# A change to a kernel

A Trainium2 kernel in raw Bass. Each change is traced through the code before it is run; then its result is given, and at the end why.

## The inputs

From the reference program:

~~~python
D_MODEL = 1024
BATCH = 1
SEQ = 512
DEPTH = 1
D_MIX = D_MODEL
CONV_CH = D_MIX // 2
CONV_WIDTH = 31
FOX_HEADS = 8
FOX_HEAD_DIM = 64
FOX_WIDTH = FOX_HEADS * FOX_HEAD_DIM
Q_BLOCK = 128
N_MEM = 256
MEM_HEADS = 4
MEM_HEAD_DIM = 128
MEM_INNER = MEM_HEADS * MEM_HEAD_DIM
D_FF = 4 * D_MODEL
EPS = 1e-6
NEG_INF = -1e30
IN_COLS = 2 * CONV_CH + 3 * FOX_WIDTH + FOX_HEADS
DEPTH_2 = 2
N_MIXERS = 2
N_MLA_LAYERS = (DEPTH_2 + 1) // N_MIXERS
N_HYENA_LAYERS = DEPTH_2 // N_MIXERS
MLA_HEADS = 8
QK_NOPE_DIM = 128
QK_ROPE_DIM = 64
V_HEAD_DIM = 128
Q_LORA_RANK = 384
KV_LORA_RANK = 256
MLA_IN_DIM = Q_LORA_RANK + KV_LORA_RANK + QK_ROPE_DIM
ROPE_THETA = 10000.0
HYENA_ORDER = 2
HYENA_EMB_DIM = 33
HYENA_FILTER_WIDTH = 64
HYENA_FAST_DECAY = 0.3
HYENA_SLOW_DECAY = 1.5
HYENA_TARGET = 1e-2
SHORT_CONV_WIDTH = 3
D_FF_2 = 2816
FFN_CONV_WIDTH = 3
NORM_EPS = 1e-5
RMS_EPS = 1e-6
DEEPNORM_ALPHA = (2.0 * DEPTH_2) ** 0.25
DEEPNORM_BETA = (8.0 * DEPTH_2) ** -0.25
def setup_inputs(seed=0):
    out = dict(first_inputs(seed))
    for name, value in second_inputs(seed + 1).items():
        if name != "x":
            out[name + "_2"] = value
    return out
def setup_inputs(seed=0):
    import zlib
    import numpy as np
    out = dict(_drawn_inputs(seed))
    spreads = {}
    factors = {'mla_g_q_2': 8.0,
     'mla_g_kv_2': 8.0,
     'hy_freq_2': 4.566,
     'hy_d_bias_2': 4.884,
     'ln1_b_2': 2.675}
    for name, (base, spread) in spreads.items():
        noise = np.random.default_rng([zlib.crc32(name.encode()), seed]).standard_normal(out[name].shape)
        drawn = base * np.exp(spread * noise) if base else spread * noise
        out[name] = __import__('jax').numpy.asarray(drawn.astype(out[name].dtype))
    for name, factor in factors.items():
        out[name] = (out[name] * factor).astype(out[name].dtype)
    return out
~~~

## The kernel

This version passes the check below. Parts that the changes do not touch are left out, as marked.

~~~python
from contextlib import ExitStack
import numpy as np
import concourse.bass as bass
from concourse import mybir
F = mybir.dt.float32
R = mybir.dt.float32r
I32 = mybir.dt.int32
ALU = mybir.AluOpType
ACT = mybir.ActivationFunctionType
AX = mybir.AxisListType.X
S = 512
D = 1024
# ... lines 13 to 26 left out
PCOLS = [("g_mix_pre", 8), ("g_mix_post", 8), ("g_mem_pre", 8), ("g_mem_post", 8), ("g_memkv", 8),
         ("g_mlp_pre", 8), ("g_mlp_post", 8), ("conv_w", 124), ("conv_b", 4), ("cln_g", 4), ("cln_b", 4),
         ("g_q", 3), ("g_kv", 2), ("w_short", 72), ("d_bias", 16), ("ffn_conv0", 132), ("ffn_conv1", 132),
         ("ln1_g0", 8), ("ln1_b0", 8), ("ln2_g0", 8), ("ln2_b0", 8),
         ("ln1_g1", 8), ("ln1_b1", 8), ("ln2_g1", 8), ("ln2_b1", 8), ("b_forget", 8),
# ... lines 32 to 57 left out
POOL_LOW = (2, 4, 6)
# ... lines 59 to 67 left out
    def then_inc(self, sem, n):
        return self
QUIET = Quiet()
class Values:
# ... lines 72 to 75 left out
    def up(self, sem, *names, by=1):
        n = self.count[id(sem)] = self.count.get(id(sem), 0) + by
# ... lines 78 to 80 left out
    def now(self, sem):
        return sem, self.count.get(id(sem), 0)
    def at(self, *name):
        if not self.final:
            return None, 0
        return self.value[name]
class Lane:
    def __init__(self, eng):
        self.eng, self.passed = eng, {}
    def wait_ge(self, sem, value):
        if self.eng is None or self.passed.get(id(sem), 0) >= value:
            return
        self.eng.wait_ge(sem, value)
        self.passed[id(sem)] = value
# ... lines 95 to 106 left out
    def act(self, out, src, fn, scale=1.0, bias=0.0, total=None):
        if self.eng is None:
            return QUIET
        if total is not None:
            return self.eng.activation(out, src, fn, bias=bias, scale=scale, accum_out=total)
        if fn == ACT.Copy:
            return self.eng.activation(out, src, fn, scale=scale)
        return self.eng.activation(out, src, fn, scale=scale, bias=bias)
    def copy(self, out, src, scale=1.0):
        return self.act(out, src, ACT.Copy, scale)
    def tt(self, out, a, b, op):
        return QUIET if self.eng is None else self.eng.tensor_tensor(out, a, b, op)
    def ts(self, out, a, s1, s2, o1, o2=None):
        if self.eng is None:
            return QUIET
        if s2 is None:
            return self.eng.tensor_scalar(out, a, s1, None, o1)
        return self.eng.tensor_scalar(out, a, s1, s2, o1, o2)
    def stt(self, out, a, s, b, o1, o2):
        if self.eng is None:
            return QUIET
        return self.eng.scalar_tensor_tensor(out=out, in0=a, scalar=s, in1=b, op0=o1, op1=o2)
    def low(self, out, src, high):
        return self.tt(out, src, high.bitcast(F), ALU.subtract)
# ... lines 131 to 142 left out
        self.n, self.order, self.slot, self.before = n, [], {}, {}
# ... lines 144 to 146 left out
        self.before[name] = self.order[k - self.n] if k >= self.n else None
# ... lines 148 to 192 left out
def build(nc, t):
    es = ExitStack()
    BASE = 16512
    def sb(name, kb, shape, dt=F):
# ... lines 197 to 199 left out
    with es:
        psum = [es.enter_context(nc.psum_tensor(f"ps{i}", [128, 512], F)) for i in range(8)]
        acc, act_tile, dve_tile, pool_tile = sem("acc"), sem("act_tile"), sem("dve_tile"), sem("pool_tile")
# ... lines 203 to 214 left out
        up, at, now = V.up, V.at, V.now
        ring = temporaries()
        bank_of, earlier = {}, {}
        X = sb("X", 0, [128, 8, 512])
# ... lines 219 to 247 left out
        HH = sb("HH", A, [128, 8, 512], R)
        HL = sb("HL", A + 16, [128, 8, 512], R)
# ... lines 250 to 293 left out
        CQH = sb("CQH", A + 32, [128, 3, 512], R)
        CQL = sb("CQL", A + 38, [128, 3, 512], R)
        CVH = sb("CVH", A + 44, [128, 2, 512], R)
        CVL = sb("CVL", A + 48, [128, 2, 512], R)
# ... lines 298 to 329 left out
        def par(name, i=0, p=slice(0, 128)):
            c = POFF[name] + i
            return PAR[p, c:c + 1]
        def place(n):
            return W3[n] if n in THIRD else (WH[n % 2], WL[n % 2])
        def bank(*group):
            return psum[bank_of[group]]
# ... lines 337 to 361 left out
        def tensor_program(pe):
# ... lines 363 to 479 left out
            def feat(k):
                return HH[:, k, :], HL[:, k, :]
# ... lines 482 to 530 left out
            for k in range(8):
                pe.wait_ge(*at("hn", 0, k))
# ... lines 533 to 549 left out
            gemm("ag", CH["win_ag"][0:2], 8, 2, feat, lambda k: ("hn", 0, k), between=turn_f)
# ... lines 551 to 556 left out
            gemm("ag", CH["win_ag"][2:4], 8, 2, feat, lambda k: ("hn", 0, k), base=4, head=False)
            vb = [open_bank("v", b) for b in range(4)]
            for c, n in enumerate(CH["win_v"]):
                wh, wl = chunk(n)
                for b in range(4):
                    for k in range(4):
                        kk = 4 * c + k
                        ins = pe.mm3(vb[b][:], HH[:, kk, blk(b)], HL[:, kk, blk(b)], wh[:, 512 * k:512 * k + 512],
# ... lines 565 to 672 left out
            def mem_q(n):
# ... lines 674 to 676 left out
                for k in range(8):
                    col = (2 * k + n % 2) * 128
                    pe.wait_ge(*at("hn", 1, k))
# ... lines 680 to 709 left out
            for k in range(8):
                for n in range(2):
                    col = (2 * k + n) * 128
                    pe.wait_ge(*at("hn", 1, k))
# ... lines 714 to 739 left out
            gemm("up", CH["w_up"], 8, 2, feat, lambda k: ("hn", 2, k), after_up)
# ... lines 741 to 774 left out
            gemm("mi", CH["mla_in"], 8, 2, feat, lambda k: ("hn", 3, k), within=within_in)
# ... lines 776 to 861 left out
            def after_deep(d, n):
                if n == 1:
                    total("cen", d, ap=X[:, 0, :], need=("dx", d, 0), hold=d % 2 == 0)
                for k in ({4: (0,), 5: (1, 2), 6: (3, 4), 7: (5, 6)} if d % 2 else {4: (0, 1), 5: (2, 3)}).get(n, ()):
# ... lines 866 to 881 left out
            def scaled(d, c):
                spread("rstd", d, c, slot=20 + 2 * (c or 0), nb=4 if c is None else 2)
# ... lines 884 to 911 left out
            def ffn(l):
                gemm(("fu", l), CH[f"up2_{l}"], 8, 2, feat, lambda k: ("hn", 4 if l == 0 else 6, k),
# ... lines 914 to 933 left out
            gemm("hy", CH["hy_in"], 8, 2, feat, lambda k: ("hn", 5, k), after_hy)
# ... lines 935 to 990 left out
        def scalar_program(act):
# ... lines 992 to 1001 left out
            def out(*names):
                return up(act_tile, *names)
            def high(dst, src, name, scale=1.0):
                act.copy(dst, src, scale).then_inc(*out((*name, "hi")))
# ... lines 1006 to 1060 left out
            def x_high(k):
# ... lines 1062 to 1064 left out
                act.act(HH[:, k, :], X[:, k, :], ACT.Identity, par("g_mix_pre", k)).then_inc(*out(("hn", 0, k, "hi")))
# ... lines 1066 to 1124 left out
            act.copy(NHI[:], CHI[:].bitcast(F), -1.0).then_inc(*out(("nhi",)))
            act.wait_ge(*at("cum_"))
            act.copy(NLO[:], CLO[:].bitcast(F), -1.0).then_inc(*out(("nlo",)))
# ... lines 1128 to 1132 left out
            for b in range(4):
                act.wait_ge(*at("v", b))
                act.wait_ge(*at("inv", "xs"))
                act.act(VH[:, b, :], bank("v", b)[:], ACT.Identity, SM[:, 4 + b:5 + b]).then_inc(*out(("vv", b, "hi")))
# ... lines 1137 to 1162 left out
            def fox_norm(h):
                for i in range(4):
# ... lines 1165 to 1167 left out
                    act.act(p, p, ACT.Identity, SM[:, s:s + 1]).then_inc(*out(("pn", h, i)))
# ... lines 1169 to 1191 left out
            for h in range(8):
# ... lines 1193 to 1201 left out
                if h == 7:
                    for j in range(4):
# ... lines 1204 to 1207 left out
                        high(HH[:, j, :], CO[:, j, :], ("cat", j))
# ... lines 1209 to 1236 left out
            def post(s, Y, g2, *need):
                for k in range(8):
# ... lines 1239 to 1241 left out
                    if k and g2 is None:
                        high(HH[:, k, :], X[:, k, :], ("hn", s, k))
                    elif k:
                        act.act(HH[:, k, :], X[:, k, :], ACT.Identity, par(g2, k)).then_inc(*out(("hn", s, k, "hi")))
# ... lines 1246 to 1274 left out
            def mem_norm(h):
                for i in range(2):
                    s, p = 32 * (h % 2) + 168 + i, PM[h % 2][:, i, :]
                    act.wait_ge(*at("rcp", "ms_", h))
                    act.act(p, p, ACT.Identity, SM[:, s:s + 1]).then_inc(*out(("mp", h, i)))
# ... lines 1280 to 1337 left out
            for c, n in enumerate(CH["w_up"]):
# ... lines 1339 to 1342 left out
                for k in {13: (0,), 14: (1, 2)}.get(c, ()):
# ... lines 1344 to 1418 left out
            def mla_exp(h):
# ... lines 1420 to 1422 left out
                for i in range(4):
                    s = 32 * (h % 2) + 168 + i
                    act.wait_ge(*at("rcp", "ls", h))
                    act.act(PA[:, i, :], PA[:, i, :], ACT.Identity, SM[:, s:s + 1]).then_inc(*out(("lp", h, i)))
# ... lines 1427 to 1432 left out
            def mla_out(h):
                act.wait_ge(*at("lo", h))
                high(HH[:, h, :], bank("lo", h)[:], ("lom", h))
            mla_k(0)
            rotated(0)
            mla_exp(0)
            mla_v(0)
            for p in range(4):
                mla_turned(2 * p)
                mla_exp(2 * p + 1)
                mla_out(2 * p)
                if p < 3:
                    nope(p + 1)
                    query(p + 1)
                    mla_k(p + 1)
                    rotated(p + 1)
                mla_turned(2 * p + 1)
                if p < 3:
                    mla_exp(2 * p + 2)
                mla_out(2 * p + 1)
                if p < 3:
                    mla_v(p + 1)
            def deep_square(d, k, c=None):
                p = tokens(c)
                act.wait_ge(*at("cx", d, k, *piece(c)))
                act.wait_ge(*at("tf", *ring.before["dc", d, k]))
                act.act(tmp("dc", d, k)[:, p], X[:, k, p], ACT.Square, ROOT_D).then_inc(*out(("dcq", d, k, *piece(c))))
            def deep(d, n):
                for k in {3: (0,), 4: (1, 2), 5: (3, 4), 6: (5, 6) if d % 2 else (5,), 7: (7,) if d % 2 else ()}.get(n, ()):
                    deep_square(d, k)
            def deep_root(d, c):
                v = SM[:, 24:28] if c is None else SM[:, 24 + 2 * c:26 + 2 * c]
                act.wait_ge(*at("var", d, c))
                act.act(v, v, ACT.Sqrt, 1.0, par("eps5")).then_inc(*out(("sd", d, c)))
            def deep_norm(d):
                b = ("ln1_b0", "", "ln1_b1")[d]
                deep_square(d, 6, 0)
                deep_square(d, 7, 0)
                deep_square(d, 6, 1)
                deep_root(d, 0)
                deep_square(d, 7, 1)
                for c in range(2):
                    p = tokens(c)
                    for k in range(1 - c, 8):
                        act.wait_ge(*at("xn", d, k, *piece(c)))
                        act.act(HH[:, k, p], X[:, k, p], ACT.Identity, 1.0, par(b, k)).then_inc(
                            *out(("hn", 4 + d, k, "hi", *piece(c))))
                        if k in POOL_LOW:
                            act.act(X[:, k, p], X[:, k, p], ACT.Identity, 1.0, par(b, k)).then_inc(
                                *out(("x1", d, k, *piece(c))))
# ... lines 1483 to 1489 stand in the diff
                g, b = ("ln2_g0", "ln2_b0") if d == 1 else ("ln2_g1", "ln2_b1")
                deep_root(d, None)
                if not split:
                    act.wait_ge(*at("mu", d, None))
                    act.copy(RS[:], bank("mu", d, None)[:]).then_inc(*out(("mus",)))
                    act.wait_ge(*at("rstd", d, None))
                    act.copy(DG[:], bank("rstd", d, None)[:]).then_inc(*out(("rstds",)))
                for k in range(8):
                    act.wait_ge(*at("xn", d, k))
# ... lines 1499 to 1507 stand in the diff
                    for i in (2 * c, 2 * c + 1):
                        act.wait_ge(*at(("fu", l), i))
                        if i >= 4:
                            act.wait_ge(*at("pad", l, i - 4))
                        else:
                            act.wait_ge(*at("pads", l))
                        act.copy(PADB[i % 4][:, 1:513], bank(("fu", l), i)[:]).then_inc(
                            *out(("padded", l, i), ("free", ("fu", l), i)))
                        if i % 2:
                            act.wait_ge(*at("conv", l, i))
                            o = tmp("fu", l, i)[:]
                            act.act(o, o, ACT.Silu).then_inc(*out(("gate", l, i)))
                            if i in (35, 37, 39):
                                down_high(("fd", l), (i - 35) // 2)
                            if 3 <= i < 11:
                                for k in (i - 3, i - 2):
                                    if k not in POOL_LOW:
                                        deep_shift(2 * l, k)
                roots_next()
                act.wait_ge(*at("pad", l, 43))
                down(("fd", l), CH[f"down2_{l}"], 22, lambda m: deep(2 * l + 1, m))
                deep_norm_whole(2 * l + 1, l == 0)
            roots_next()
            for c, n in enumerate(CH["mla_o"]):
                weights(n + 1)
                deep(0, 2 * c)
                deep(0, 2 * c + 1)
            act.wait_ge(*at("lo", 7))
            weights(CH["mla_o"][-1] + 2)
            deep_norm(0)
            ffn(0)
            def z_high(o, j):
                act.wait_ge(*at("tz", o, j))
                if o == 1:
                    act.wait_ge(*at("yh", 0, 7))
                p3 = bank("tz", o, j)[:].rearrange("p (a c) -> p a c", a=4)
                high(ZH[o][:, :, blk(j)], p3, ("zh", o, j))
            for c, n in enumerate(CH["hy_in"]):
                weights(n + 1)
                for i in (2 * c, 2 * c + 1):
# ... lines 1548 to 1553 stand in the diff
                act.wait_ge(*at("yf", o, k, 0))
                act.wait_ge(*at("yf", o, k, 1))
                if k >= 4:
                    act.wait_ge(*at("y_used", o, k - 4))
                elif k == 0:
                    act.wait_ge(*at(*(("zi", 0, 7) if o else ("hy", 23))))
                else:
                    act.wait_ge(*at("zf", o, 3, 1, 1))
                high(YH[o][k % 4][:], YF[o][:, k, :], ("yh", o, k))
            def hy_high(k):
                act.wait_ge(*at("z2", 1, k))
                act.wait_ge(*at("yh", 1, 7))
                act.copy(HYH[:, k, 0:256], VG[0][:, k, 0:256]).then_inc(*out(("hz", k, "hi1")))
                act.copy(HYH[:, k, 256:512], VG[0][:, k, 511:255:-1]).then_inc(*out(("hz", k, "hi2")))
            weights(CH["dft_i"][0])
            for o in range(2):
                for k in range(4):
                    y_high(o, k)
                if o:
                    weights(CH["hy_o"][0])
                for k in range(4, 8):
                    y_high(o, k)
                for m in range(8):
                    if o:
                        hy_high(m)
                    else:
                        z_high(1, m)
            for c, n in enumerate(CH["hy_o"]):
                weights(n + 1)
                deep(2, 2 * c)
                deep(2, 2 * c + 1)
            act.wait_ge(*at("z2", 1, 6))
            act.wait_ge(*at("z2", 1, 7))
            weights(CH["hy_o"][-1] + 2)
            deep_norm(2)
            ffn(1)
        def vector_program(dve):
            taps = [0]
            def out(*names):
                return up(dve_tile, *names)
            def weights(n):
                cols, s = CHUNKS[n][2], n % 2
                h = cols // 2
                dve.wait_ge(*at("w_high", n))
                dve.low(WL[s][:, h:cols], W32[s][:, h:cols], WH[s][:, h:cols]).then_inc(*up(w_low2, ("w_low2", n)))
            def low(dst, src, hi, name, *names):
                dve.wait_ge(*at(*name, "hi"))
                dve.low(dst, src, hi).then_inc(*out(name, *names))
# ... lines 1602 to 1609 left out
            dve.ts(SM[0:64, 196:197], SM[0:64, 195:196], 1.0 / TWO_PI, None, ALU.mult).then_inc(*out())
            def reduce_angle(arg, P, *names):
                kq = TMP[4][0:P, :]
                dve.wait_ge(*now(dve_tile))
                dve.ts(kq, arg, 1.0 / TWO_PI, MAGIC, ALU.mult, ALU.add).then_inc(*out())
                dve.wait_ge(*now(dve_tile))
                dve.ts(kq, kq, MAGIC, None, ALU.subtract).then_inc(*out())
                for c in (C1, C2, C3):
                    dve.wait_ge(*now(dve_tile))
                    dve.stt(arg, kq, -c, arg, ALU.mult, ALU.add).then_inc(*out())
                dve.wait_ge(*now(dve_tile))
                dve.ts(arg, arg, PI_IN, -PI_IN, ALU.min, ALU.max).then_inc(*out(*names))
            def layer(l):
                for c in range(2):
# ... lines 1624 to 1627 left out
                    dve.ts(arg, arg, SM[0:64, 192 + l:193 + l], SM[0:64, 196:197], ALU.add, ALU.mult).then_inc(*out())
                    dve.wait_ge(*now(dve_tile))
                    dve.ts(kq, arg, MAGIC, None, ALU.add).then_inc(*out())
                    dve.wait_ge(*now(dve_tile))
                    dve.stt(TMP[3 if l == 1 else 0][0:64, p], kq, MAGIC, arg, ALU.subtract, ALU.subtract).then_inc(
# ... lines 1633 to 1660 left out
            def h_difference(n):
                sgn, o, c, rb = UNITS[n]
                b = bank("h", sgn, o, 2 + rb, c)
                dve.tt(b[:], TMP[n % 2][:], b[:], ALU.subtract).then_inc(
                    *out(("ht", sgn, o, 2 + rb, c), *[("tf", "fa", n % 2)] * (n >= 14)))
            def h_low(n, d):
                sgn, o, c, rb = UNITS[n]
                q = 2 * d + rb
                low(HPL[:, sgn, q, half(c)], bank("h", sgn, o, q, c)[:], HPH[:, sgn, q, half(c)],
# ... lines 1670 to 1672 left out
            for c in range(2):
                p = slice(256 * c, 256 * c + 256)
                low(H3L[:, p], TMP[0][0:64, p], H3H[:, p], ("fh3", c))
# ... lines 1676 to 1688 left out
            for k in range(8):
                dve.wait_ge(*at("hn", 0, k, "hi"))
                dve.stt(HL[:, k, :], X[:, k, :], par("g_mix_pre", k), HH[:, k, :].bitcast(F), ALU.mult,
                        ALU.subtract).then_inc(*out(("hn", 0, k)))
# ... lines 1693 to 1711 left out
            dve.ts(SM[:, 96:128], SM[:, 32:64], 0.0, None, ALU.min).then_inc(*out())
            dve.wait_ge(*now(dve_tile))
            dve.wait_ge(*at("ln"))
            dve.tt(SM[:, 128:160], SM[:, 96:128], SM[:, 64:96], ALU.subtract).then_inc(*out(("lf",)))
            def convolve(n, upto):
                while n and taps[0] < len(TAPS) and TAPS[taps[0]][0] <= upto:
# ... lines 1718 to 1721 left out
                    if w == 0:
# ... lines 1723 to 1728 left out
                        dve.ts(sums, U[:, j, 0:512], par("conv_w", 31 * j), par("conv_b", j), ALU.mult,
                               ALU.add).then_inc(*out(("tap", j, 0)))
                    elif w < 30:
                        dve.wait_ge(*at("tap", j, w - 1))
                        dve.stt(sums, U[:, j, w:w + 512], par("conv_w", 31 * j + w), sums, ALU.mult,
                                ALU.add).then_inc(*out(("tap", j, w)))
                    else:
                        dve.wait_ge(*at("tap", j, 29))
                        dve.stt(CO[:, j, :], U[:, j, 30:542], par("conv_w", 31 * j + 30), sums, ALU.mult,
# ... lines 1738 to 1752 left out
            low(CLO[:], bank("cum")[0:8, :], CHI[:], ("cum_",), ("free", "cum"))
# ... lines 1754 to 1757 left out
            for b in range(4):
                dve.wait_ge(*at("vv", b, "hi"))
                dve.stt(VL[:, b, :], bank("v", b)[:], SM[:, 4 + b:5 + b], VH[:, b, :].bitcast(F), ALU.mult,
                        ALU.subtract).then_inc(*out(("vv", b), ("free", "v", b)))
                convolve(2, 3)
            def qk_out(n):
# ... lines 1764 to 1768 left out
                dve.stt(tmp("qk", n)[:], bank("qk", n)[:], 1.0 if n % 2 else 0.125, RS[:], ALU.mult, ALU.mult).then_inc(
                    *out(("qkt", n), ("free", "qk", n)))
                if n % 2:
                    low(KL[:, j, :], tmp("qk", n)[:], KH[:, j, :], ("k", j), ("tf", "qk", n))
                else:
                    low(QL[:, j, :], tmp("qk", n)[:], QH[:, j, :], ("q", j), ("tf", "qk", n))
                if n == 2:
                    convolve(3, 3)
            def maximum(group, nk, scale, slot):
# ... lines 1778 to 1782 left out
                dve.ts(mx, mx, scale, -1.0, ALU.mult, ALU.mult).then_inc(*out(("max", *group)))
# ... lines 1784 to 1786 left out
            def fox_max(h):
                s = 32 * (h % 2) + 160
                for i in range(4):
                    dve.wait_ge(*at("fs", h, max(i, 1)))
                    dve.rmax(SM[:, s + i:s + i + 1], logits(h, i)).then_inc(*out())
                    if i:
                        mx = SM[:, s + (0 if i == 1 else i):s + i + 1]
                        dve.wait_ge(*now(dve_tile))
                        dve.ts(mx, mx, -1.0, None, ALU.mult).then_inc(
# ... lines 1796 to 1800 left out
            def fox_low(h):
                hd = slice(64 * (h % 2), 64 * (h % 2) + 64)
                low(QL[hd, h // 2, :], bank("fo", h)[hd, :], QH[hd, h // 2, :],
                    ("cat", 4 + h // 2) if h % 2 else ("att", h), ("free", "fo", h))
            def scaled_memory(first, last):
                for k in range(first, last + 1):
                    dve.wait_ge(*at("mrs"))
                    vacant("mn", k)
                    dve.stt(tmp("mn", k)[:, 0:256], MX[:, k, :], par("g_memkv", k), RS[:, 0:256], ALU.mult,
                            ALU.mult).then_inc(*out(("mnt", k)))
            def mem_k_low(c):
                for n in (2 * c, 2 * c + 1):
                    low(KML[:, n, :], bank("mk", n)[:, 0:256], KMH[:, n, :], ("km", n), ("free", "mk", n))
# ... lines 1814 to 1819 left out
            for h in range(8):
                for j in range(3):
                    q = turned(j)
                    low(PTL[:, q], bank("ft", h, j)[:, 0:q.stop - q.start], PTH[:, q], ("pt", h, j), ("free", "ft", h, j))
# ... lines 1824 to 1833 left out
                if h == 7:
                    for j in range(4):
                        low(HL[:, j, :], CO[:, j, :], HH[:, j, :], ("cat", j))
# ... lines 1837 to 1844 left out
                if h == 5:
                    dve.wait_ge(*at("cmu"))
                    for j in range(4):
                        dve.stt(CO[:, j, :], bank("cmu")[:], -1.0 / 512, CO[:, j, :], ALU.mult, ALU.add).then_inc(
# ... lines 1849 to 1857 left out
            def post(s, Y, g, g2):
                inverse(("ys", s), 8, [("col", "rps", s)])
                dve.wait_ge(*at("free", *earlier["yp", s]))
                for k in range(10):
                    if k < 8:
# ... lines 1863 to 1867 left out
                        dve.stt(yn, Y[:, k, :], par(g, k), bank("rps", s)[:], ALU.mult, ALU.mult).then_inc(
# ... lines 1869 to 1873 left out
                    if k == 0:
                        dve.wait_ge(*at("xr", s, 0))
                        if g2 is None:
                            dve.cast(HH[:, 0, :], X[:, 0, :]).then_inc(*out(("hn", s, 0, "hi")))
                        else:
                            dve.ts(HH[:, 0, :], X[:, 0, :], par(g2), None, ALU.mult).then_inc(*out(("hn", s, 0, "hi")))
                    if k == 0 or k > 2:
                        j = max(k - 2, 0)
                        dve.wait_ge(*at("hn", s, j, "hi"))
                        if g2 is None:
                            dve.low(HL[:, j, :], X[:, j, :], HH[:, j, :]).then_inc(*out(("hn", s, j)))
                        else:
                            dve.stt(HL[:, j, :], X[:, j, :], par(g2, j), HH[:, j, :].bitcast(F), ALU.mult,
                                    ALU.subtract).then_inc(*out(("hn", s, j)))
# ... lines 1888 to 1894 left out
            for b in range(2):
                low(VML[:, b, :], bank("mv", b)[:], VMH[:, b, :], ("vm", b), ("free", "mv", b))
            add_squares(1, Y1, 1, 2)
            def mq_out(n):
                low(QML[:, n, :], bank("mq", n)[:], QMH[:, n, :], ("qm", n), ("free", "mq", n))
# ... lines 1900 to 1910 left out
            def mem_rcp(h):
# ... lines 1912 to 1915 left out
                for i in (2, 3):
                    p = PM[h % 2][:, i, :]
                    dve.ts(p, p, SM[:, s + 8 + i:s + 9 + i], None, ALU.mult).then_inc(*out(("mp", h, i)))
            def mem_low(h):
                for j in range(2):
                    low(PML[h % 2][:, j, :], bank("mt", h, j)[:], PMH[h % 2][:, j, :], ("pm", h, j),
                        ("free", "mt", h, j))
            def mem_out(h):
                low(OML[:, h, :], bank("mo", h)[:], OMH[:, h, :], ("om", h), ("free", "mo", h))
# ... lines 1925 to 1932 left out
            dve.ts(SM[:, 24:28], SM[:, 4:8], -MEM_SCALE, None, ALU.mult).then_inc(*out())
            dve.ts(SM[:, 20:24], SM[:, 4:8], MEM_SCALE, None, ALU.mult).then_inc(*out(("mscale",)))
# ... lines 1935 to 1955 left out
            def down_low(group, k):
                low(MRL[k % 5][:], MID[:, k, :], MRH[k % 5][:], (group, "in", k))
            inverse(("st", 2), 0, [("col", "rs", 2)])
            for n in range(32):
# ... lines 1960 to 1965 left out
                dve.stt(MID[:, n, :], tm[:], 0.0, tm[:], ALU.max, ALU.mult).then_inc(
# ... lines 1967 to 1975 left out
            dve.ts(ANG[:], ANG[:], par("inv"), None, ALU.mult).then_inc(*out())
            reduce_angle(ANG[:], 128, ("angle",))
            dve.wait_ge(*at("sine"))
            dve.ts(SN[:], SN[:], par("sgn"), None, ALU.mult).then_inc(*out(("tab",)))
            def normed(name, group, k, src, g, hi, lo, ready, last):
                dve.wait_ge(*at(group))
                vacant(name, k)
                dve.stt(tmp(name, k)[:], src, par(g, k), bank(group)[:], ALU.mult, ALU.mult).then_inc(
# ... lines 1984 to 1988 left out
            def low_part(name, k, ready):
                hi, lo = (CQH, CQL) if name == "nq" else (CVH, CVL)
                low(lo[:, k, :], tmp(name, k)[:], hi[:, k, :], (ready, k), ("tf", name, k))
# ... lines 1992 to 2009 left out
            low(KRL[:], AN2[:], KRH[:], ("kr",))
            def nope(p):
                for m in range(2):
                    low(QNL[:, m, :], bank("uq", p, m)[:], QNH[:, m, :], ("qn", p, m), ("free", "uq", p, m))
# ... lines 2014 to 2021 left out
            def rotated(p):
                for m in range(2):
                    hd, other = slice(64 * m, 64 * m + 64), slice(64 - 64 * m, 128 - 64 * m)
                    low(QR[m][other, :], tmp("rq", p)[hd, :], QR[m][hd, :], ("qr", p, m), *[("tf", "rq", p)] * m)
            def mla_k(p):
                for m in range(2):
                    low(KNL[:, m, :], bank("kn", p, m)[:], KNH[:, m, :], ("kn_", p, m), ("free", "kn", p, m))
            def mla_v(p):
                for b in range(2):
                    low(V2L[:, 2 * b:2 * b + 2, :], bank("v2", p, b)[:].rearrange("p (a c) -> p a c", a=2),
                        V2H[:, 2 * b:2 * b + 2, :], ("vl", p, b), ("free", "v2", p, b))
            def mla_max(h):
                slot = 32 * (h % 2) + 160
                for i in range(4):
# ... lines 2036 to 2039 left out
                    dve.ts(mx, mx, MLA_SCALE, -1.0, ALU.mult, ALU.mult).then_inc(*out(("max", "ls", h, i)))
# ... lines 2041 to 2044 left out
            def mla_turned(h):
                for j in range(4):
                    low(PAL[:, j, :], bank("lt", h, j)[:], PAH[:, j, :], ("lpt", h, j), ("free", "lt", h, j))
            def mla_out(h):
                low(HL[:, h, :], bank("lo", h)[:], HH[:, h, :], ("lom", h), ("free", "lo", h))
# ... lines 2050 to 2073 left out
            def residual(d, group, n, c=None):
                p = tokens(c)
                dve.wait_ge(*at(group, n, *piece(c)))
                dve.stt(X[:, n, p], X[:, n, p], ALPHA, bank(group, n)[:, p], ALU.mult, ALU.add).then_inc(
                    *out(("dx", d, n, *piece(c)), *[("free", group, n)] * (c != 0)))
            def centre(d, k, c=None):
# ... lines 2080 to 2082 left out
                dve.stt(X[:, k, p], bank("cen", d)[:, p], -1.0 / 128, X[:, k, p], ALU.mult, ALU.add).then_inc(
                    *out(("cx", d, k, *piece(c)), *[("free", "cen", d)] * (k == 7 and c != 0)))
            def deep(d, group, n):
                residual(d, group, n)
                for k in {3: (0,), 4: (1, 2), 5: (3, 4), 6: (5, 6), 7: (7,)}.get(n, ()):
                    centre(d, k)
            def moments(d, c):
# ... lines 2090 to 2092 left out
                dve.ts(mu, bank("ds", d, c)[:, 0:w], 1.0 / D, None, ALU.mult).then_inc(
# ... lines 2094 to 2098 left out
                dve.tt(va, bank("dq", d, c)[:, 0:w], sq, ALU.subtract).then_inc(
                    *out(("var", d, c), ("free", "dq", d, c)))
            def deviation(d, c):
                w, h = (4, 0) if c is None else (2, 2 * c)
                dve.wait_ge(*at("sd", d, c))
                dve.recip(SM[:, 20 + h:20 + h + w], SM[:, 24 + h:24 + h + w]).then_inc(*out(("col", "rstd", d, c)))
            def deep_norm(d, group):
                g, b = ("ln1_g0", "ln1_b0") if d == 0 else ("ln1_g1", "ln1_b1")
                def centred(k, c):
                    p = tokens(c)
                    dve.wait_ge(*at("mu", d, c))
                    dve.tt(X[:, k, p], X[:, k, p], bank("mu", d, c)[:, 0:256], ALU.subtract).then_inc(
                        *out(("xm", d, k, c), *[("free", "mu", d, c)] * (k == 7)))
                def scaled(k, c):
                    p = tokens(c)
                    dve.wait_ge(*at("xm", d, k, c))
                    dve.wait_ge(*at("rstd", d, c))
                    dve.stt(X[:, k, p], X[:, k, p], par(g, k), bank("rstd", d, c)[:, 0:256], ALU.mult,
                            ALU.mult).then_inc(*out(("xn", d, k, *piece(c)), *[("free", "rstd", d, c)] * (k == 7)))
                def hn_low(k, c):
                    p = tokens(c)
                    dve.wait_ge(*at("hn", 4 + d, k, "hi", *piece(c)))
                    dve.stt(HL[:, k, p], X[:, k, p], par(b, k), HH[:, k, p].bitcast(F), ALU.add,
                            ALU.subtract).then_inc(*out(("hn", 4 + d, k, *piece(c))))
                residual(d, group, 6, 0)
                centre(d, 5)
                centre(d, 6, 0)
                residual(d, group, 7, 0)
                centre(d, 7, 0)
                residual(d, group, 6, 1)
                centre(d, 6, 1)
                moments(d, 0)
                deviation(d, 0)
                for c in range(2):
                    centred(0, c)
                    if c:
                        centred(1, c)
                    for k in range(9):
                        if k < 8:
                            scaled(k, c)
                        if c == 0 and k == 0:
                            dve.wait_ge(*at("xn", d, 0, 0))
                            dve.ts(HH[:, 0, 0:256], X[:, 0, 0:256], par(b), None, ALU.add).then_inc(
                                *out(("hn", 4 + d, 0, "hi", 0)))
                            hn_low(0, 0)
                            residual(d, group, 7, 1)
                            centre(d, 7, 1)
                            centred(1, 0)
                        elif k and (c or k > 1) and k - 1 not in POOL_LOW:
                            hn_low(k - 1, c)
                        if k + 2 < 8:
                            centred(k + 2, c)
                        if c == 0 and k == 3:
                            moments(d, 1)
                        if c == 0 and k == 5:
                            deviation(d, 1)
            def deep_norm_whole(d, split):
                g, b = ("ln2_g0", "ln2_b0") if d == 1 else ("ln2_g1", "ln2_b1")
                n = 8 if split else 6
                moments(d, None)
                deviation(d, None)
                def centred(k):
                    dve.wait_ge(*at("mu", d, None))
                    dve.tt(X[:, k, :], X[:, k, :], bank("mu", d, None)[:], ALU.subtract).then_inc(
                        *out(("xm", d, k), *[("free", "mu", d, None)] * (k == n - 1)))
                if not split:
                    dve.wait_ge(*at("mus"))
                centred(0)
                centred(1)
                for k in range(9):
# ... lines 2169 to 2188 stand in the diff
                    cw, j = f"ffn_conv{l}", n // 2 + (22 if n % 2 else 0)
                    o = tmp("fu", l, n)[:]
                    dve.wait_ge(*at("padded", l, n))
                    vacant("fu", l, n)
                    dve.ts(o, q[:, 0:512], par(cw, 3 * j), None, ALU.mult).then_inc(*out())
                    dve.wait_ge(*now(dve_tile))
                    dve.stt(o, q[:, 1:513], par(cw, 3 * j + 1), o, ALU.mult, ALU.add).then_inc(*out())
                    dve.wait_ge(*now(dve_tile))
                    dve.stt(o, q[:, 2:514], par(cw, 3 * j + 2), o, ALU.mult, ALU.add).then_inc(
                        *out(("conv", l, n), ("pad", l, n)))
                    if n % 2:
                        dve.wait_ge(*at("gate", l, n))
                        dve.tt(MID[:, n // 2, :], tmp("fu", l, n - 1)[:], o, ALU.mult).then_inc(
                            *out((("fd", l), "mid", n // 2), ("tf", "fu", l, n), ("tf", "fu", l, n - 1)))
                        if n in (35, 37, 39):
                            down_low(("fd", l), (n - 35) // 2)
                for k in range(3, 22):
                    down_low(("fd", l), k)
                for n in range(8):
                    deep(2 * l + 1, ("fd", l), n)
                deep_norm_whole(2 * l + 1, l == 0)
            for n in range(6):
                deep(0, "lw", n)
            deep_norm(0, "lw")
            ffn(0)
            def z_low(o, j):
                p3 = bank("tz", o, j)[:].rearrange("p (a c) -> p a c", a=4)
                low(ZL[o][:, :, blk(j)], p3, ZH[o][:, :, blk(j)], ("zh", o, j), ("free", "tz", o, j))
            for n in range(24):
                q, o, y = PADH[n % 2], VG[n // 8][:, n % 8, :], tmp("hy", n)
                dve.wait_ge(*at("hpad", n))
                vacant("hy", n)
                dve.ts(y[:], q[:, 0:512], par("w_short", 3 * n), None, ALU.mult).then_inc(*out())
                dve.wait_ge(*now(dve_tile))
                dve.stt(y[:], q[:, 1:513], par("w_short", 3 * n + 1), y[:], ALU.mult, ALU.add).then_inc(*out())
                dve.wait_ge(*now(dve_tile))
                w2 = par("w_short", 3 * n + 2)
                dve.stt(o[:, 0:256], q[:, 2:258], w2, y[:, 0:256], ALU.mult, ALU.add)
                dve.stt(o[:, 511:255:-1], q[:, 258:514], w2, y[:, 256:512], ALU.mult, ALU.add).then_inc(
                    *out(("hyu", n), ("tf", "hy", n)))
                if 11 <= n < 19:
                    z_low(0, n - 11)
            def y_low(o, k):
                low(YL[o][k % 4][:], YF[o][:, k, :], YH[o][k % 4][:], ("yh", o, k))
            def hy_low(k):
                dve.wait_ge(*at("hz", k, "hi1"))
                dve.low(HYL[:, k, 0:256], VG[0][:, k, 0:256], HYH[:, k, 0:256])
                dve.wait_ge(*at("hz", k, "hi2"))
                dve.low(HYL[:, k, 256:512], VG[0][:, k, 511:255:-1], HYH[:, k, 256:512]).then_inc(*out(("hz", k)))
# ... lines 2238 to 2257 left out
            def inverse_low(k):
# ... lines 2259 to 2261 left out
                dve.low(WL[n % 2][:, p], W32[n % 2][:, p], WH[n % 2][:, p]).then_inc(
                    *up(w_low2, ("di", k), *[("w_low2", n)] * (k == 7)))
            for o in range(2):
# ... lines 2265 to 2279 left out
                for m in range(8):
# ... lines 2281 to 2288 left out
                    dve.stt(both, both, db, ps[:, 0:256].unsqueeze(1).broadcast_to([128, 2, 256]), ALU.mult,
# ... lines 2290 to 2292 left out
                    dve.tt(v2, v2, ps[:, 256:512], ALU.subtract).then_inc(*out(("zv", o, m), ("free", "zi", o, m)))
# ... lines 2294 to 2312 left out
        def pool_program(pool):
            done = [0]
            def weights(n):
                while done[0] <= min(n, len(CHUNKS) - 1):
# ... lines 2317 to 2321 left out
                    for q in range(0, cols, step):
                        p = slice(q, q + step)
                        ins = pool.low(place(i)[1][:, p], W32[s][:, p], place(i)[0][:, p])
                    ins.then_inc(*up(w_low, ("w_low", i)))
            def out(*names):
                return up(pool_tile, *names)
            def wp(sgn, o, c):
# ... lines 2329 to 2335 left out
                pool.tt(filter_sum(sgn, o, c), FW[:, c0:c0 + 512], FW[:, c0 + 1024:c0 + 1536],
                        ALU.subtract if sgn else ALU.add).then_inc(*out(("wpt", sgn, o, c)))
            def wp_low(sgn, o, c):
                q = 1024 * sgn + 512 * c
                pool.wait_ge(*at("wp", sgn, o, c, "hi"))
                pool.low(WPL[:, q:q + 512], filter_sum(sgn, o, c), WPH[:, q:q + 512]).then_inc(
# ... lines 2342 to 2352 left out
            pool.wait_ge(*at("wfh", "hi"))
            pool.low(FL[:], F32[:], FH[:]).then_inc(*out(("wf_",)))
# ... lines 2355 to 2379 left out
            pool.fill(QA[:].bitcast(F), 1.0).then_inc(*out(("qa",)))
            pool.fill(KA[:].bitcast(F), 1.0).then_inc(*out(("ka",)))
# ... lines 2382 to 2387 left out
            for q in (4, 2, 1):
                pool.tt(MSQ[:, 0:q, :], MSQ[:, 0:q, :], MSQ[:, q:2 * q, :], ALU.add).then_inc(*out(("msum", q)))
                if q > 1:
                    pool.wait_ge(*at("msum", q))
            for j in range(1, 4):
                pool.wait_ge(*at("tap", j, 30))
                if j > 1:
                    pool.wait_ge(*at("cacc", j - 1))
                pool.tt(DG[:], CO[:, 0, :] if j == 1 else DG[:], CO[:, j, :], ALU.add).then_inc(*out(("cacc", j)))
            add_up(CO2[:, 0, :], lambda j: CO2[:, j, :], 3, ("csq",), ("c2acc",))
            weights(13)
            for k in range(8):
                pool.wait_ge(*at("hm", k, "hi"))
                pool.low(HML[:, k, :], tmp("mn", k)[:, 0:256], HMH[k]).then_inc(*out(("hm", k), ("tf", "mn", k)))
            def squares(s, name, start, end):
                add_up(DG[:], lambda n: tmp(name, n)[:], min(end, 5), ("ysq", s), ("yacc", s), (name,), start)
            def post(s, Y):
                for k in range(2, 8):
                    pool.wait_ge(*at("yn", s, k))
                    pool.tt(X[:, k, :], X[:, k, :], Y[:, k, :], ALU.add).then_inc(*out(("xr", s, k)))
            for c, n in enumerate(CH["w_out"]):
                weights(n + 1)
                squares(1, "y1", max(2 * c, 1), 2 * c + 1)
            weights(CH["w_mq"][0])
            post(1, Y1)
            for c, n in enumerate(CH["w_mo"]):
                weights(n + 1)
                squares(2, "y2", max(4 * c, 1), 4 * c + 3)
            weights(CH["w_mo"][-1] + 2)
            post(2, Y2)
            weights(CH["w_down"][-1])
            squares(3, "y3", 1, 5)
            weights(CH["w_down"][-1] + 2)
            post(3, Y3)
            weights(CH["mla_in"][1] + 1)
            add_up(DG[:], lambda n: tmp("cq", n)[:], 1, ("cqsq",), ("cqadd",), ("cq",))
            def deep(d, start, end):
                add_up(DG[:], lambda k: tmp("dc", d, k)[:], min(end, 5), ("dcq", d), ("qacc", d), ("dc", d),
                       max(start, 1))
            def deep_norm(d, ahead):
                weights(ahead)
                for c in range(2):
                    p = tokens(c)
                    for k in POOL_LOW:
                        pool.wait_ge(*at("x1", d, k, *piece(c)))
# ... lines 2433 to 2439 stand in the diff
                pool.wait_ge(*at("rstd", 2 * l, 1))
                for q in PADB:
                    pool.fill(q[:, 0:1], 0.0)
                for q in PADB:
                    ins = pool.fill(q[:, 513:514], 0.0)
                ins.then_inc(*out(("pads", l)))
            for n, (start, end) in zip(CH["mla_o"], ((0, -1), (0, 0), (1, 4), (5, 7))):
                weights(n + 1)
                deep(0, start, end)
            deep_norm(0, CH["mla_o"][-1] + 2)
            pads(0)
            weights(CH["down2_0"][-1] + 1)
            deep(1, 0, 7)
            deep_norm_whole(1, CH["down2_0"][-1] + 2)
            pool.wait_ge(*at("rstd", 1, None))
            for q in PADH:
                pool.fill(q[:, 0:1], 0.0)
            for q in PADH:
                ins = pool.fill(q[:, 513:514], 0.0)
            ins.then_inc(*out(("hpads",)))
            def z_turn(o, j, *need):
                a, b, tm = VG[0][:, j, 0:256], VG[0][:, j, 256:512], turning(o, j)
                pool.wait_ge(*at(*need))
                if o == 0:
                    pool.wait_ge(*at("tf", *ring.before["zt", o, j]))
                elif j >= 2:
                    pool.wait_ge(*at("tf", "zt", 1, j - 2))
                pool.tt(tm[:, 0:256], a, b, ALU.add)
                pool.tt(tm[:, 256:512], a, b, ALU.subtract).then_inc(*out(("zs", o, j)))
            for c, n in enumerate(CH["hy_in"]):
                weights(n + 1)
                for i in (2 * c, 2 * c + 1):
                    if 10 <= i < 18:
                        z_turn(0, i - 10, "hyu", i - 10)
            weights(CH["dft_i"][0])
            for o in range(2):
                for m, c in GROUPS[o]:
                    q = [tmp("q", o, m, c, i)[:] for i in range(4)]
                    pool.wait_ge(*at("yr", o, m, c))
                    if o == 1:
                        pool.wait_ge(*at("zi", 0, 7))
                    else:
                        pool.wait_ge(*at("hy", 23))
                    pool.tt(YF[o][:, 2 * m, half(c)], q[0], q[1], ALU.subtract).then_inc(
                        *out(("yf", o, 2 * m, c), ("tf", "q", o, m, c, 0), ("tf", "q", o, m, c, 1)))
# ... lines 2485 to 2503 left out
            for k in (6, 7):
# ... lines 2505 to 2508 left out
                pool.tt(X[:, k, :], X[:, k, :], RS[:], ALU.subtract).then_inc(*out(("xm", 3, k)))
                pool.wait_ge(*at("xm", 3, k))
                pool.wait_ge(*at("rstds"))
                pool.tt(X[:, k, :], X[:, k, :], DG[:], ALU.mult).then_inc(*out(("xn", 3, k)))
        def sync_program(sp):
# ... lines 2514 to 2572 left out
            for q, (dst, src, row) in enumerate([(QA, CHI, 0), (QA, CLO, 1), (KA, NHI, 2), (KA, NLO, 3)]):
                for g in range(2):
                    sp.dma(dst[row:row + 97:32, g, :].bitcast(F), src[4 * g:4 * g + 4, :].bitcast(F)).then_inc(
# ... lines 2576 to 2612 left out
            for k in range(8):
                sp.wait_ge(*at("x1", 1, k))
# ... lines 2615 to 2634 left out
            for k in range(8):
                sp.wait_ge(*at("x1", 3, k))
# ... lines 2637 to 2772 left out
def kernel(**inputs):
# ... lines 2774 to 2780 left out
    t["out"] = nc.dram_tensor("out_0", (128, 8, 512), F, kind="ExternalOutput").ap()
    t["kd"] = nc.dram_tensor("kd", (2, 9, 128, 1024), F, kind="Internal").ap()
    t["ed"] = nc.dram_tensor("ed", (2, 1024), F, kind="Internal").ap()
    t["xd"] = nc.dram_tensor("xd", (128, 8, 512), F, kind="Internal").ap()
# ... lines 2785 to 2788 left out
~~~

## The check

Each version is built for the chip and then run in the instruction-level simulator with its race detector on. The run must end, and the outputs must be finite and agree with the reference within bounds. A version can fail by a data race, a semaphore race, a deadlock, NaN or inf, wrong values, a read of memory that it has not written, or a refusal by the build. The simulator fills memory that was never written with NaN and refuses most reads of bytes that still belong to an earlier tile. The race detector takes semaphore waits and drains, with what follows from them, as order. Queue order serves between TensorE's matmuls and transposes, except in the row-tile case below; on another engine it does not order a compute instruction's write after an earlier compute instruction's read, whatever the distance. It also counts as data races, when nothing orders them, two engines on one PSUM bank and 32-partition quadrant, reads included; two matmuls from different row tiles of one tiling mode into one bank and quadrant; and two Pool instructions in which different Q7 cores both read or both write the same 16 partitions, the cores being counted from each operand's start partition. A wait on an engine's compute instruction covers its earlier compute instructions. Most reads of SBUF or PSUM bytes last written under another tensor's name are refused, padding included.

## Change 1, to the kernel above

~~~diff
--- before.py
+++ after.py
@@ -1483,7 +1483,7 @@
                         if c == 0 and k == 4:
                             deep_root(d, 1)
             def deep_shift(d, k):
-                b = ("ln1_b0", "", "ln1_b1")[d]
+                b = ("ln1_b0", "ln2_b0", "ln1_b1")[d]
                 act.wait_ge(*at("hn", 4 + d, k))
                 act.act(X[:, k, :], X[:, k, :], ACT.Identity, 1.0, par(b, k)).then_inc(*out(("x1", d, k)))
             def deep_norm_whole(d, split):
@@ -1499,9 +1499,12 @@
                     if split and k == 0:
                         continue
                     if split:
-                        act.act(HH[:, k, :], X[:, k, :], ACT.Identity, par(g, k), par(b, k))
-                    act.act(X[:, k, :], X[:, k, :], ACT.Identity, par(g, k), par(b, k)).then_inc(
-                        *out(("x1", d, k), ("hn", 4 + d, k, "hi")))
+                        act.act(HH[:, k, :], X[:, k, :], ACT.Identity, 1.0, par(b, k)).then_inc(
+                            *out(("hn", 4 + d, k, "hi")))
+                        if k in POOL_LOW:
+                            act.act(X[:, k, :], X[:, k, :], ACT.Identity, 1.0, par(b, k)).then_inc(*out(("x1", d, k)))
+                    else:
+                        act.act(X[:, k, :], X[:, k, :], ACT.Identity, par(g, k), par(b, k)).then_inc(*out(("x1", d, k)))
             def ffn(l):
                 for c, n in enumerate(CH[f"up2_{l}"]):
                     weights(n + 1)
@@ -1548,6 +1551,8 @@
                     act.wait_ge(*at("hy", i))
                     act.wait_ge(*at(*(("hyu", i - 2) if i >= 2 else ("hpads",))))
                     act.copy(PADH[i % 2][:, 1:513], bank("hy", i)[:]).then_inc(*out(("hpad", i), ("free", "hy", i)))
+                    for k in {0: (0, 1), 1: (3, 5), 2: (7,)}.get(i, ()):
+                        deep_shift(1, k)
                     if 11 <= i < 19:
                         z_high(0, i - 11)
             def y_high(o, k):
@@ -2169,20 +2174,22 @@
                     if k < n:
                         dve.wait_ge(*at("xm", d, k))
                         dve.wait_ge(*at(*(("rstd", d, None) if split else ("rstds",))))
-                        dve.tt(X[:, k, :], X[:, k, :], bank("rstd", d, None)[:], ALU.mult).then_inc(
-                            *out(("xn", d, k), *[("free", "rstd", d, None)] * (k == n - 1)))
+                        names = [("xn", d, k), *[("free", "rstd", d, None)] * (k == n - 1)]
+                        if split:
+                            dve.stt(X[:, k, :], X[:, k, :], par(g, k), bank("rstd", d, None)[:], ALU.mult,
+                                    ALU.mult).then_inc(*out(*names))
+                        else:
+                            dve.tt(X[:, k, :], X[:, k, :], bank("rstd", d, None)[:], ALU.mult).then_inc(*out(*names))
                     if split and k == 0:
                         dve.wait_ge(*at("xn", d, 0))
-                        dve.ts(HH[:, 0, :], X[:, 0, :], par(g), par(b), ALU.mult, ALU.add).then_inc(
-                            *out(("hn", 4 + d, 0, "hi")))
-                        dve.ts(X[:, 0, :], X[:, 0, :], par(g), par(b), ALU.mult, ALU.add).then_inc(*out(("x1", d, 0)))
-                        dve.wait_ge(*at("x1", d, 0))
-                        low(HL[:, 0, :], X[:, 0, :], HH[:, 0, :], ("hn", 4 + d, 0))
+                        dve.ts(HH[:, 0, :], X[:, 0, :], par(b), None, ALU.add).then_inc(*out(("hn", 4 + d, 0, "hi")))
+                    j = max(k - 1, 0)
+                    if split and k != 1 and j not in POOL_LOW:
+                        dve.wait_ge(*at("hn", 4 + d, j, "hi"))
+                        dve.stt(HL[:, j, :], X[:, j, :], par(b, j), HH[:, j, :].bitcast(F), ALU.add,
+                                ALU.subtract).then_inc(*out(("hn", 4 + d, j)))
                     if k + 2 < n:
                         centred(k + 2)
-                    j = k - 1
-                    if split and j in (2, 5, 7):
-                        low(HL[:, j, :], X[:, j, :], HH[:, j, :], ("hn", 4 + d, j))
             def ffn(l):
                 for n in range(44):
                     q = PADB[n % 4]
@@ -2433,7 +2440,8 @@
                         pool.low(HL[:, k, p], X[:, k, p], HH[:, k, p]).then_inc(*out(("hn", 4 + d, k, *piece(c))))
             def deep_norm_whole(d, ahead):
                 weights(ahead)
-                for k in (1, 3, 4, 6):
+                for k in POOL_LOW:
+                    pool.wait_ge(*at("x1", d, k))
                     pool.wait_ge(*at("hn", 4 + d, k, "hi"))
                     pool.low(HL[:, k, :], X[:, k, :], HH[:, k, :]).then_inc(*out(("hn", 4 + d, k)))
             def pads(l):
~~~

### Trace

1. Hunks in order.
- ACT `deep_shift`: the bias for d=1 becomes "ln2_b0".
- ACT `deep_norm_whole`: split now writes HH as X + b and signals `hn 5 k hi`. It rewrites X only for k in (2,4,6) and signals `x1`. The non-split path drops the `hn .. hi` name.
- ACT `hy_in` loop: `deep_shift(1, k)` at i=0 (0,1), i=1 (3,5) and i=2 (7).
- DVE `deep_norm_whole`: split multiplies by g and by the rstd bank in one stt. HH[0] is X + b. HL comes from `(X + b) - HH` for j outside POOL_LOW.
- Pool `deep_norm_whole`: lows for k = 2,4,6 after `x1` and `hi`, instead of 1,3,4,6.
No buffer grows.

2. Values at split, d=1. DVE makes X = (x-mu)·g·rstd. ACT then takes HH = rounded(1.0·X + b), the g factor having moved out of ACT. For k=2, ACT also makes X = X + b, and Pool's `pool.low(HL.., X.., HH..)` gives (X+b)-HH. For k=1, DVE computes `X add par(b,1) subtract HH` from the unshifted X. Both give HH+HL = normalised·g + b. The later shift leaves the same X in the end. For d=3, DVE still multiplies without g and ACT applies `par(g,k), par(b,k)`; k=6,7 come from Pool as plain products (`xn 3 k`) and get g and b on ACT as well. No mismatch in either path.

3. Coverage of HL. With j = max(k-1,0) and k != 1: k=0 gives j=0; k=2 gives 1; k=3 gives 2, skipped; k=4 gives 3; k=5 is skipped; k=6 gives 5; k=7 is skipped; k=8 gives 7. DVE thus covers 0,1,3,5,7 and Pool 2,4,6. Each `("hn",5,k)` is signalled once.

4. Coverage of x1. ACT signals 2,4,6 in the norm; the table signals 0,1,3,5,7 in `hy_in`. The sync loop's `sp.wait_ge(*at("x1", 1, k))` for k=0..7 finds every name. For k=0 the name moves from `dve_tile` to `act_tile`; `at` carries the semaphore with the value.

5. Could `deep_shift(1,k)` overwrite X before DVE has read it? It begins `act.wait_ge(*at("hn", 4 + d, k))`, which is ("hn",5,k), the increment on DVE's stt that reads X[:,k]. For k=0 that semaphore wait also covers the earlier HH ts on DVE. For k=1, ACT's own HH read of X is older; DVE waited for `hn 5 1 hi`, which that activation signals, before its stt. So ACT's write follows its own read through DVE. Both orders come from semaphores.

6. For k=2,4,6 ACT reads X into HH and the next ACT instruction rewrites X in place. Is the write ordered after the read? The check says queue order alone does not serve for a write after a read. The Trainium skill page on PSUM calls the ScalarE queue strict FIFO, which is an issue rule. The printed pair in `deep_norm` (HH, then X for POOL_LOW, same slices) has exactly this shape, as did the replaced HH-then-X pair, and both were accepted under the same detector; the access form is unchanged. No wait between them is visible. The new pair covers fewer k, so between its two instructions it adds no new overlap.

7. Pool reads X[:,2] after `x1 5-side` ACT completion: `pool.wait_ge(*at("x1", d, k))`, a wait on the instruction that wrote X. It also waits for HH through `hi`. DVE no longer touches X[:,2] after `xn`, which ACT waited for. Correction of the label: the name is ("x1",1,2).

8. DVE at k=0: `xm` and `rstd` waits, stt in place, a wait for `xn 1 0`, ts into HH[0], a wait for `hi`, then stt into HL[0]. The removed X rewrite took the wait on `x1 1 0` with it; nothing there now reads a shifted X. At k=8, j=7 waits for `hn 5 7 hi` from ACT, which waited for `xn 1 7`, signalled at k=7. No cycle here.

9. Operands: the new stt has in0 X in SBUF, a [128,1] scalar from PAR, in1 in PSUM and its output in SBUF. That is one PSUM tensor input, as the PSUM page of the Trainium skill permits for VectorE. The `free rstd` name stays on k = n-1 = 7. The HL stt takes two SBUF inputs, both starting at partition 0.

10. HH and HL overwrites: `xn 1 k` depends on the rstd bank, hence on the preceding down GEMM; the up GEMM that read HH through `feat` is earlier still. Moving HL[1] and HL[3] from Pool to DVE keeps the `hi` wait. The next reader is the `hy` GEMM through `("hn",5,k)`.

11. Removed names: `("hn",7,k,"hi")` from d=3. No printed reader has index 7; `gemm` uses 0 to 6, and Pool's `deep_norm_whole` is called printed only with d=1.

12. Deadlock question. At i=0 ACT has waited for `hy 0`, whose GEMM needs all eight `hn 5 k`, so deep_shift finds them met. The sync stores of X now wait until i=2. Before i=2, ACT runs `weights(CH["hy_in"][1] + 1)`, which needs that chunk's load. If the sync queue issued this load behind the eight `x1 1 k` waits, ACT and sync would block each other. Chunks hy_in[0] and hy_in[1] are already needed by Pool's `weights(CH["down2_0"][-1] + 2)` before its lows. The third chunk's place relative to the store loop is in left-out lines, so no cycle is shown.

13. Does anything overwrite X before its delayed store? The `hyu` writes go to VG, whose printed waits name no X store, so VG evidently does not rely on one. Other tensors over X's bytes are in left-out lines; their waits on the store would move with it. Residual of d=2 comes much later. ZH's first write is at i=11, after the last shift at i=2.

14. Weighing: arithmetic, coverage, names and cross-engine order all close. The riskiest new access is ACT's delayed in-place rewrite of X[:,k], closed by `act.wait_ge(*at("hn", 4 + d, k))`. The remaining doubt is where the unseen sync loads stand beside the X store. The forecast is a pass, with deadlock as the main alternative.

Verdict before the run: it passes the check (chance of passing: 77 in 100).

### Result

The version passed the check. It also gave the right result on a Trainium2 chip.

## Why change 1 passed

A near version failed with a data race:

~~~text
RaceCondition: Single-core race (core 0)
READ(X_49) without proper synchronization with prior op WRITE(X_49) which is Activation instruction #829, but this READ is only synchronized with Activation instructions through #828.
Prior Instruction I-3326 : ACT Activation out=[dt.float32@X_49_set+1024:[[4096, 128], [1, 512]]] in=[dt.float32@X_49_set+1024:[[4096, 128], [1, 512]], dt.float32@PAR_70_set+575:[[627, 128], [1, 1]], 1, 0] func=ActivationFunctionType.Identity  update:S[act_tile]++1
[cut]
~~~

From that version to this one:

~~~diff
--- before.py
+++ after.py
@@ -2442,4 +2442,5 @@
                 weights(ahead)
                 for k in POOL_LOW:
+                    pool.wait_ge(*at("x1", d, k))
                     pool.wait_ge(*at("hn", 4 + d, k, "hi"))
                     pool.low(HL[:, k, :], X[:, k, :], HH[:, k, :]).then_inc(*out(("hn", 4 + d, k)))
~~~

The easiest place to break is the Pool low for k in `POOL_LOW` (2, 4, 6). ScalarE now issues two activations per such k. The first writes HH and signals `("hn", 4 + d, k, "hi")`; the second rewrites `X[:, k, :]` in place with the bias and signals `("x1", d, k)`. Before the change one increment, on the X rewrite, carried both names, so the `hi` wait alone covered both writes. After the change `hi` stands one instruction earlier, and Pool needs `pool.wait_ge(*at("x1", d, k))` before `pool.low(HL[:, k, :], X[:, k, :], HH[:, k, :])`.

The near version lacks only that wait. Its message names a WRITE of X_49 by Activation instruction #829, with the READ synchronized only through #828. The offset +1024 is 2 × 512, so k = 2; `Identity` in place with scale 1 and a PAR operand is the new shift. The reader is not printed, but is likely the Pool low. The deciding rule comes from the message: a wait covers an engine's instructions only up to the one whose increment it awaits.

The delayed shifts of k = 0, 1, 3, 5, 7 are held by `act.wait_ge(*at("hn", 4 + d, k))`, met by DVE's stt that reads the unshifted X.

The trace in hindsight. The forecast was right. Step 7 decides it, with the `x1` wait before Pool's read; step 5 closes the delayed shifts. Step 14 ranks the delayed rewrite as riskiest, while the near run failed at step 7's place.

Step 11, "`gemm` uses 0 to 6", is false: the printed `gemm` calls use 0, 2, 3, 4, 5 and 6, and index 1 is waited for outside them, in `mem_q` and a direct loop. Nothing changes.

Steps 6, 12 and 13 rest on left-out lines or a guess. The pass settles the deadlock doubt and the detector's view of the HH-then-X pair.

To carry over. When one increment that carried two names is split over two instructions, check each reader of the later write: a wait on the earlier name no longer covers it.
